# S5 tile loop: input buffers moved to the idle FFN activation tensors, four deep, and the table load split into two parts

A Trainium2 kernel in raw Bass, reviewed for correctness before it was run.

## The reference

~~~python
import math
import jax
import jax.numpy as jnp
from jax import lax
import numpy as np
D_MODEL = 1024
BATCH = 1
SEQ = 1024
DEPTH = 2
N_META = 16
HEAD_DIM = 128
HA = 4
HB = 4
DA = HA * HEAD_DIM
DB = HB * HEAD_DIM
CONV_WIDTH = 4
CHUNK = 64
Q_BLOCK = 128
W_IN_COLS = 4 * DA + 2 * HA + 3 * DB
SSM_WIDTH = D_MODEL
GROUP = 16
N_GROUPS = SSM_WIDTH // GROUP
STATE = 64
D_FF = int(math.ceil(8 * D_MODEL / 3 / 256)) * 256
N_EVEN = (DEPTH + 1) // 2
N_ODD = DEPTH // 2
EPS = 1e-6
kernel_name = "hybrid_deltanet_stickbreak_s5_trunk"
def rms_norm(x, w):
    xf = x.astype(jnp.float32)
    y = xf * lax.rsqrt(jnp.mean(xf * xf, axis=-1, keepdims=True) + EPS)
    return (y * w.astype(jnp.float32)).astype(x.dtype)
def gated_rms_norm(o, z, w):
    of = o.astype(jnp.float32)
    y = of * lax.rsqrt(jnp.mean(of * of, axis=-1, keepdims=True) + EPS) * w.astype(jnp.float32)
    return (y * jax.nn.silu(z.astype(jnp.float32))).astype(z.dtype)
def l2_normalize(t):
    return t * lax.rsqrt(jnp.sum(t * t, axis=-1, keepdims=True) + EPS)
def pad_seq(t, front, back):
    return jnp.pad(t, [(0, 0), (front, back)] + [(0, 0)] * (t.ndim - 2))
def causal_depthwise_conv(x, w):
    k_len = w.shape[0]
    return lax.conv_general_dilated(
        x, w[:, None, :], window_strides=(1,), padding=[(k_len - 1, 0)],
        dimension_numbers=("NWC", "WIO", "NWC"), feature_group_count=x.shape[-1])
def gated_delta_rule_chunked(q, k, v, g, beta):
    bsz, seq_len, n_h, dk = q.shape
    dv = v.shape[-1]
    n_chunks = seq_len // CHUNK
    def chunks(t):
        t = t.reshape((bsz, n_chunks, CHUNK, n_h) + t.shape[3:])
        return jnp.moveaxis(jnp.moveaxis(t, 1, 0), 3, 2)
    qc, kc, vc, gc, bc = chunks(q), chunks(k), chunks(v), chunks(g), chunks(beta)
    G = jnp.cumsum(gc, axis=-1)
    incl = jnp.tril(jnp.ones((CHUNK, CHUNK), dtype=bool))
    strict = jnp.tril(jnp.ones((CHUNK, CHUNK), dtype=bool), -1)
    diff = G[..., :, None] - G[..., None, :]
    decay = jnp.where(incl, jnp.exp(jnp.where(incl, diff, 0.0)), 0.0)
    kb = kc * bc[..., None]
    lower = jnp.where(strict, jnp.einsum("nbhid,nbhjd->nbhij", kb, kc) * decay, 0.0)
    eye = jnp.eye(CHUNK, dtype=lower.dtype)
    rhs = jnp.concatenate([vc * bc[..., None], kb * jnp.exp(G)[..., None]], axis=-1)
    sol = lax.linalg.triangular_solve(lower + eye, rhs, left_side=True, lower=True,
                                      unit_diagonal=True)
    u_c, w_c = sol[..., :dv], sol[..., dv:]
    qk = jnp.where(incl, jnp.einsum("nbhid,nbhjd->nbhij", qc, kc) * decay, 0.0)
    q_dec = qc * jnp.exp(G)[..., None]
    k_dec = kc * jnp.exp(G[..., -1:] - G)[..., None]
    g_last = jnp.exp(G[..., -1])
    def step(S, xs):
        qk_n, qd_n, kd_n, u_n, w_n, gl_n = xs
        v_new = u_n - jnp.einsum("bhck,bhkv->bhcv", w_n, S)
        o = jnp.einsum("bhck,bhkv->bhcv", qd_n, S) + jnp.einsum("bhij,bhjv->bhiv", qk_n, v_new)
        S = S * gl_n[..., None, None] + jnp.einsum("bhck,bhcv->bhkv", kd_n, v_new)
        return S, o
    S0 = jnp.zeros((bsz, n_h, dk, dv), dtype=qc.dtype)
    _, o = lax.scan(step, S0, (qk, q_dec, k_dec, u_c, w_c, g_last))
    o = jnp.moveaxis(jnp.moveaxis(o, 2, 3), 0, 1)
    return o.reshape(bsz, seq_len, n_h, dv)
def stick_breaking_attention(q, k, v):
    bsz, seq_len, n_h, dh = q.shape
    n_blocks = -(-seq_len // Q_BLOCK)
    lp = n_blocks * Q_BLOCK
    q, k, v = pad_seq(q, 0, lp - seq_len), pad_seq(k, 0, lp - seq_len), pad_seq(v, 0, lp - seq_len)
    scale = dh ** -0.5
    key_pos = jnp.arange(lp)
    def block(start):
        qb = lax.dynamic_slice_in_dim(q, start, Q_BLOCK, axis=1)
        z = jnp.einsum("bqhd,bkhd->bhqk", qb, k, preferred_element_type=jnp.float32) * scale
        causal = key_pos[None, :] < (start + jnp.arange(Q_BLOCK))[:, None]
        log_1m = jnp.where(causal, jax.nn.log_sigmoid(-z), 0.0)
        csum = jnp.cumsum(log_1m, axis=-1)
        log_w = jax.nn.log_sigmoid(z) + (csum[..., -1:] - csum)
        w = jnp.where(causal, jnp.exp(log_w), 0.0)
        return jnp.einsum("bhqk,bkhd->bqhd", w.astype(v.dtype), v)
    out = lax.map(block, jnp.arange(n_blocks) * Q_BLOCK)
    out = jnp.moveaxis(out, 0, 1).reshape(bsz, lp, n_h, dh)
    return out[:, :seq_len]
def deltanet_stickbreak_mixer(u, w_in, conv_w, a_log, dt_bias, out_norm, w_out):
    bsz, seq_len, _ = u.shape
    proj = u @ w_in
    qkv_a, z_a, b_a, a_a, qkv_b = jnp.split(
        proj, [3 * DA, 4 * DA, 4 * DA + HA, 4 * DA + 2 * HA], axis=-1)
    qkv_a = jax.nn.silu(causal_depthwise_conv(qkv_a, conv_w)).astype(jnp.float32)
    q_a, k_a, v_a = (t.reshape(bsz, seq_len, HA, HEAD_DIM) for t in jnp.split(qkv_a, 3, axis=-1))
    q_a = l2_normalize(q_a) * HEAD_DIM ** -0.5
    k_a = l2_normalize(k_a)
    beta = jax.nn.sigmoid(b_a.astype(jnp.float32))
    g = -jnp.exp(a_log.astype(jnp.float32)) * jax.nn.softplus(
        a_a.astype(jnp.float32) + dt_bias.astype(jnp.float32))
    front = CHUNK - N_META
    back = (-(seq_len + front)) % CHUNK
    o_a = gated_delta_rule_chunked(pad_seq(q_a, front, back), pad_seq(k_a, front, back),
                                   pad_seq(v_a, front, back), pad_seq(g, front, back),
                                   pad_seq(beta, front, back))[:, front:front + seq_len]
    o_a = gated_rms_norm(o_a, z_a.reshape(bsz, seq_len, HA, HEAD_DIM), out_norm)
    q_b, k_b, v_b = (t.reshape(bsz, seq_len, HB, HEAD_DIM) for t in jnp.split(qkv_b, 3, axis=-1))
    o_b = stick_breaking_attention(q_b, k_b, v_b)
    o = jnp.concatenate([o_a.reshape(bsz, seq_len, DA), o_b.reshape(bsz, seq_len, DB)], axis=-1)
    return o @ w_out
def s5_mixer(u, w_in, lam_re, lam_im, log_step, b_re, b_im, c_re, c_im, d_skip, w_glu):
    bsz, seq_len, _ = u.shape
    h = (u @ w_in).astype(jnp.float32)
    hg = h.reshape(bsz, seq_len, N_GROUPS, GROUP)
    lam_re = lam_re.astype(jnp.float32)
    lam_im = lam_im.astype(jnp.float32)
    dt = jnp.exp(log_step.astype(jnp.float32))[:, None]
    mag = jnp.exp(lam_re * dt)
    a_re = mag * jnp.cos(lam_im * dt)
    a_im = mag * jnp.sin(lam_im * dt)
    den = lam_re * lam_re + lam_im * lam_im
    f_re = ((a_re - 1.0) * lam_re + a_im * lam_im) / den
    f_im = (a_im * lam_re - (a_re - 1.0) * lam_im) / den
    b_re = b_re.astype(jnp.float32)
    b_im = b_im.astype(jnp.float32)
    bb_re = f_re[..., None] * b_re - f_im[..., None] * b_im
    bb_im = f_re[..., None] * b_im + f_im[..., None] * b_re
    bu_re = jnp.einsum("gpc,blgc->lbgp", bb_re, hg)
    bu_im = jnp.einsum("gpc,blgc->lbgp", bb_im, hg)
    a_re_l = jnp.broadcast_to(a_re, (seq_len, 1, N_GROUPS, STATE))
    a_im_l = jnp.broadcast_to(a_im, (seq_len, 1, N_GROUPS, STATE))
    def combine(e1, e2):
        ar1, ai1, br1, bi1 = e1
        ar2, ai2, br2, bi2 = e2
        return (ar1 * ar2 - ai1 * ai2, ar1 * ai2 + ai1 * ar2,
                ar2 * br1 - ai2 * bi1 + br2, ar2 * bi1 + ai2 * br1 + bi2)
    _, _, x_re, x_im = lax.associative_scan(combine, (a_re_l, a_im_l, bu_re, bu_im), axis=0)
    y = (jnp.einsum("gcp,lbgp->blgc", c_re.astype(jnp.float32), x_re)
         - jnp.einsum("gcp,lbgp->blgc", c_im.astype(jnp.float32), x_im))
    y = y.reshape(bsz, seq_len, SSM_WIDTH) + d_skip.astype(jnp.float32) * h
    y = jax.nn.gelu(y).astype(u.dtype)
    val, gate = jnp.split(y @ w_glu, 2, axis=-1)
    return val * jax.nn.sigmoid(gate)
def swiglu_ffn(x, w_gate, w_up, w_down):
    return (jax.nn.silu(x @ w_gate) * (x @ w_up)) @ w_down
def setup_inputs(seed: int = 0) -> dict:
    key = jax.random.key(seed)
    ks = jax.random.split(key, 32)
    f32 = jnp.float32
    def nrm(k, shape, scale):
        return jax.random.normal(k, shape, f32) * scale
    def gain(k, shape):
        return 1.0 + 0.02 * jax.random.normal(k, shape, f32)
    dt = jnp.exp(jax.random.uniform(ks[13], (N_EVEN, HA), f32, math.log(1e-3), math.log(1e-1)))
    lam_im0 = jnp.pi * jnp.arange(STATE, dtype=f32)
    return {
        "x": nrm(ks[0], (BATCH, SEQ, D_MODEL), 1.0),
        "meta_tokens": nrm(ks[1], (N_META, D_MODEL), 1.0),
        "norm_mix_pre": gain(ks[2], (DEPTH, D_MODEL)),
        "norm_mix_post": gain(ks[3], (DEPTH, D_MODEL)),
        "norm_ffn_pre": gain(ks[4], (DEPTH, D_MODEL)),
        "norm_ffn_post": gain(ks[5], (DEPTH, D_MODEL)),
        "ffn_w_gate": nrm(ks[6], (DEPTH, D_MODEL, D_FF), D_MODEL ** -0.5),
        "ffn_w_up": nrm(ks[7], (DEPTH, D_MODEL, D_FF), D_MODEL ** -0.5),
        "ffn_w_down": nrm(ks[8], (DEPTH, D_FF, D_MODEL), D_FF ** -0.5),
        "hyb_w_in": nrm(ks[9], (N_EVEN, D_MODEL, W_IN_COLS), D_MODEL ** -0.5),
        "hyb_conv_w": nrm(ks[10], (N_EVEN, CONV_WIDTH, 3 * DA), CONV_WIDTH ** -0.5),
        "dn_a_log": jnp.log(jax.random.uniform(ks[11], (N_EVEN, HA), f32, 1.0, 16.0)),
        "dn_dt_bias": dt + jnp.log(-jnp.expm1(-dt)),
        "dn_out_norm": gain(ks[12], (N_EVEN, HEAD_DIM)),
        "hyb_w_out": nrm(ks[14], (N_EVEN, DA + DB, D_MODEL), (DA + DB) ** -0.5),
        "ssm_w_in": nrm(ks[15], (N_ODD, D_MODEL, SSM_WIDTH), D_MODEL ** -0.5),
        "ssm_lambda_re": -0.5 + 0.01 * jax.random.normal(ks[16], (N_ODD, N_GROUPS, STATE), f32),
        "ssm_lambda_im": lam_im0 + 0.01 * jax.random.normal(ks[17], (N_ODD, N_GROUPS, STATE), f32),
        "ssm_log_step": jax.random.uniform(ks[18], (N_ODD, N_GROUPS), f32, math.log(1e-3), math.log(1e-1)),
        "ssm_b_re": nrm(ks[19], (N_ODD, N_GROUPS, STATE, GROUP), (2 * GROUP) ** -0.5),
        "ssm_b_im": nrm(ks[20], (N_ODD, N_GROUPS, STATE, GROUP), (2 * GROUP) ** -0.5),
        "ssm_c_re": nrm(ks[21], (N_ODD, N_GROUPS, GROUP, STATE), (2 * STATE) ** -0.5),
        "ssm_c_im": nrm(ks[22], (N_ODD, N_GROUPS, GROUP, STATE), (2 * STATE) ** -0.5),
        "ssm_d": nrm(ks[23], (N_ODD, SSM_WIDTH), 1.0),
        "ssm_w_glu": nrm(ks[24], (N_ODD, SSM_WIDTH, 2 * D_MODEL), SSM_WIDTH ** -0.5),
    }
def reference(x, meta_tokens, norm_mix_pre, norm_mix_post, norm_ffn_pre, norm_ffn_post,
              ffn_w_gate, ffn_w_up, ffn_w_down, hyb_w_in, hyb_conv_w, dn_a_log, dn_dt_bias,
              dn_out_norm, hyb_w_out, ssm_w_in, ssm_lambda_re, ssm_lambda_im, ssm_log_step,
              ssm_b_re, ssm_b_im, ssm_c_re, ssm_c_im, ssm_d, ssm_w_glu):
    bsz = x.shape[0]
    meta = jnp.broadcast_to(meta_tokens[None].astype(x.dtype), (bsz, N_META, x.shape[-1]))
    h = jnp.concatenate([meta, x], axis=1)
    for i in range(DEPTH):
        j = i // 2
        hn = rms_norm(h, norm_mix_pre[i])
        if i % 2 == 0:
            m = deltanet_stickbreak_mixer(hn, hyb_w_in[j], hyb_conv_w[j], dn_a_log[j],
                                          dn_dt_bias[j], dn_out_norm[j], hyb_w_out[j])
        else:
            m = s5_mixer(hn, ssm_w_in[j], ssm_lambda_re[j], ssm_lambda_im[j], ssm_log_step[j],
                         ssm_b_re[j], ssm_b_im[j], ssm_c_re[j], ssm_c_im[j], ssm_d[j], ssm_w_glu[j])
        h = h + rms_norm(m.astype(h.dtype), norm_mix_post[i])
        hn = rms_norm(h, norm_ffn_pre[i])
        f = swiglu_ffn(hn, ffn_w_gate[i], ffn_w_up[i], ffn_w_down[i])
        h = h + rms_norm(f, norm_ffn_post[i])
    return h[:, N_META:]
_drawn_inputs = setup_inputs
def setup_inputs(seed=0):
    import zlib
    import numpy as np
    out = dict(_drawn_inputs(seed))
    spreads = {}
    factors = {'norm_mix_post': 2.724,
     'norm_ffn_post': 3.451,
     'dn_out_norm': 5.081,
     'ssm_lambda_re': 200.0,
     'ssm_lambda_im': 30.296,
     'ssm_log_step': 33.28,
     'ssm_b_re': 41.288,
     'ssm_b_im': 41.872,
     'ssm_c_re': 41.576,
     'ssm_c_im': 41.632}
    for name, (base, spread) in spreads.items():
        noise = np.random.default_rng([zlib.crc32(name.encode()), seed]).standard_normal(out[name].shape)
        drawn = base * np.exp(spread * noise) if base else spread * noise
        out[name] = jnp.asarray(drawn.astype(out[name].dtype))
    for name, factor in factors.items():
        out[name] = (out[name] * factor).astype(out[name].dtype)
    return out
~~~

## The kernel before

This version passed the check below.

Parts that the change does not touch are left out, as marked.

~~~python
from contextlib import ExitStack
import numpy as np
import concourse.bass as bass
from concourse import mybir
F32 = mybir.dt.float32
F32R = mybir.dt.float32r
I32 = mybir.dt.int32
ALU = mybir.AluOpType
ACT = mybir.ActivationFunctionType
P = 128
N_META, SEQ, D = 16, 1024, 1024
T = N_META + SEQ
KT = D // P
HEADS = 4
HD = 128
EPS = 1e-6
D_FF = 2816
PAIRS = D_FF // (2 * P)
CUTS = [(0, 352), (352, 344), (696, 344)]
LATE_CUTS = [(N_META, 352 - N_META), (352, 344), (696, 344)]
HALF_CUTS = [(0, 176), (176, 176), (352, 172), (524, 172), (696, 172), (868, 172)]
CW = 352
BLOCKS = (T + P - 1) // P
TAIL = T - (BLOCKS - 1) * P
T_ROWS = BLOCKS * P
FRONT = T_ROWS - T
DQ, DK, DV, DZ, SQ, SK, SV = 0, 4, 8, 12, 16, 20, 24
N_PROJ = 28
FIRST_FILLED = 20
FILL_STEPS = 2
G_CH, STATE, CH = 16, 64, 8
N_GROUPS = D // G_CH
S_PAIRS = N_GROUPS // 2
NJ = T // CH
NY = SEQ // CH
FIRST_Y = NJ - NY
QP = 4
GPT = 8
SLOTS = 6
STREAM = [
# ... lines 41 to 50 left out
N_SLABS = sum(n * len(s) for _, n, s in STREAM)
(MIX_PRE, MIX_POST, FFN_PRE, FFN_POST), W_CONV, W_ONORM, A_LOG, DT_BIAS = (
    [0, 16, 32, 48], 64, 112, 113, 114)
N_SMALL = 115
C_ID, C_ONES, C_INCL, C_LEVEL, C_SEL, C_STRICT, C_SHIFT = [P * i for i in (0, 1, 2, 3, 10, 18, 19)]
N_CONST = P * 21
N_CONST_USED = P * 18
LEVELS = 7
HB = P // 2
S_LRE, S_LIM, S_LOG, S_BRE, S_BIM, S_CRE, S_CIM, S_D = 0, 32, 64, 96, 608, 1120, 1632, 2144
N_S5 = S_D + N_GROUPS
S5_EARLY_AT = 11100
TOEPLITZ_LAG = PAIRS - KT
B_BC, B_PHB, B_PHA, B_PR, B_MAG8, B_D = 0, 256, 384, 456, 528, 532
N_TAB = 540
A_WIN, A_PH, A_M8, A_WOUT = 0, 1024, 2176, 2696
A_TOEPLITZ = 3720
N_SET_A, N_SET, N_SET_ALL = 2696, 3720, A_TOEPLITZ + GPT * P
LAGS = 2 * CH - 1
TWO_PI_A = 6.28125
TWO_PI_B = float(np.float32(0.00193500518798828125))
TWO_PI_C = float(2 * np.pi - TWO_PI_A - TWO_PI_B)
GROUPS_BEFORE = {"gates": 0, "in_proj": 6, "w_out_a": 90, "w_out_b": 96, "ssm_in": 114, "glu_a": 138, "glu_b": 150}
# ... lines 74 to 76 left out
V_AT = 4
HEAD_GROUPS = [(i + 4) // 4 for i in range(BLOCKS)]
def value_group(hd):
    return 0 if hd == 0 else hd * 3 + (hd - 1) * sum(HEAD_GROUPS) + sum(HEAD_GROUPS[0:V_AT + 1])
def turn_group(g):
    hd, i = divmod(g, BLOCKS)
    return 3 + hd * (3 + sum(HEAD_GROUPS)) + sum(HEAD_GROUPS[0:i]) + (3 if i > V_AT and hd < HEADS - 1 else 0)
GATE_DVE = 3
BUILD_MARKS = 27
# ... lines 86 to 122 left out
DN_WORDS = 16 * 512 + 12
# ... lines 124 to 139 left out
LEVELS_OF = [4] + [LEVELS] * (BLOCKS - 1)
# ... lines 141 to 163 left out
class Places:
    def __init__(self, carve, at):
        self.carve, self.at, self.z = carve, at, {}
    def put(self, name, *shape, n=1):
        size = int(np.prod(shape))
        views = [self.carve(self.at + i * size, *shape) for i in range(n)]
        self.at += n * size
        self.z[name] = views[0] if n == 1 else views
def s5_tables(carve, at):
    p = Places(carve, at)
    p.put("par", N_S5)
    for x in ("dt", "lr", "mag", "mag8", "ang", "sin", "half", "cos", "are", "den", "fre", "fim", "ta", "tb", "turns"):
        p.put(x, S_PAIRS)
    p.z["turns"] = p.z["turns"].bitcast(I32)
    p.put("pw", CH + 1, S_PAIRS, n=2)
    p.put("pr", S_PAIRS, CH + 1, n=2)
    p.put("ph_b", S_PAIRS, 16, n=2)
    p.put("ph_a", S_PAIRS, 9, n=2)
    p.put("tmp", S_PAIRS * G_CH, n=2)
    p.put("prod", S_PAIRS * G_CH)
    return p.z
def s5_build_views(carve, at):
    p = Places(carve, at)
    p.put("set", N_SET)
    p.put("tab", N_TAB)
    p.put("m", QP, P, n=2)
    p.put("tmp", QP * 144, n=2)
    p.put("cc", QP, 2, G_CH, n=2)
    p.put("k", P)
    p.put("dd", GPT, G_CH)
    assert p.at <= at + 3 * KT * CW
    z = p.z
    z["win"] = [carve(at + A_WIN + i * QP * P, QP, P) for i in range(2)]
    z["ph"] = [carve(at + A_PH + i * QP * 144, QP, 144) for i in range(2)]
    z["m8"] = carve(at + A_M8, QP, NJ)
    z["wout"] = [carve(at + A_WOUT + i * QP * P, QP, P) for i in range(2)]
    return z
def s5_views(carve):
    p = Places(carve, 0)
    p.put("y", GPT, NY)
    p.put("yh", SEQ)
    p.put("yg", SEQ)
    assert p.at <= 4 * T
    p.at = 4 * T
    p.put("a", N_SET_A, n=2)
    p.put("b", N_SET_ALL - N_SET_A, n=2)
    p.put("u", GPT, NJ, n=2)
    at = p.at
    p.put("rot", QP, NJ, n=4)
    p.put("x", QP, NJ + 1, n=2)
    z = p.z
    z["rot_pairs"] = [carve(at + 2 * QP * NJ * i, 2, QP, NJ) for i in range(2)]
    z["x_pair"] = carve(at + 4 * QP * NJ, 2, QP, NJ + 1)
    z["sets"] = []
    for s in range(2):
        at = 4 * T + N_SET_A * s
        w = 4 * T + 2 * N_SET_A + (N_SET_ALL - N_SET_A) * s
        z["sets"].append({
            "win": [carve(at + A_WIN + i * QP * P, QP, P) for i in range(2)],
            "ph": [carve(at + A_PH + i * QP * 144, QP, 144) for i in range(2)],
            "m8": carve(at + A_M8, QP, NJ),
            "wout": [carve(w + i * QP * P, QP, P) for i in range(2)],
            "t": carve(w + 2 * QP * P, GPT, P), "u": z["u"][s]})
    return z
def stream_uses(name, key):
    n = 0
    for phase, count, slots in STREAM:
        if phase == name:
            return n
        n += count * sum(1 for s in slots if key(s))
    return n
def first_slab(name):
    return stream_uses(name, lambda s: True)
def slots_of(name):
    return next((n, s) for phase, n, s in STREAM if phase == name)
def trunk(nc, xT, wstream, small_in, const_in, s5_in, outT):
    with ExitStack() as ctx:
        def sb(name, shape, dt=F32):
            return ctx.enter_context(nc.sbuf_tensor(name, shape, dt))
        def sem(name):
            return ctx.enter_context(nc.semaphore(name))
        resid = [nc.dram_tensor(f"resid{i}", (P, KT, T), F32, kind="Internal").ap() for i in range(3)]
        proj = nc.dram_tensor("proj", (N_PROJ, P, T_ROWS), F32, kind="Internal").ap()
        s5_u = nc.dram_tensor("s5_u", (KT, CH, P, NJ), F32, kind="Internal").ap()
        s5_y = nc.dram_tensor("s5_y", (KT, P, GPT * NY), F32, kind="Internal").ap()
        s5_tab = nc.dram_tensor("s5_tab", (P, KT + 1, N_TAB), F32, kind="Internal").ap()
        s5_set = nc.dram_tensor("s5_set", (KT, P, N_SET_ALL), F32, kind="Internal").ap()
        s5_k = nc.dram_tensor("s5_k", (G_CH, KT, GPT, LAGS * G_CH), F32, kind="Internal").ap()
        x_hi = sb("x_hi", [P, KT, T], F32R)
        x_lo = sb("x_lo", [P, KT, T], F32R)
        with ExitStack() as shared:
            place = lambda name, size: shared.enter_context(nc.sbuf_tensor(name, [P, size], F32))
# ... lines 256 to 260 left out
            filled_out = [x[:, 0:T] for x in spare_slots]
        act_hi = sb("act_hi", [P, 2, T], F32R)
        act_lo = sb("act_lo", [P, 2, T], F32R)
        w_hi = sb("w_hi", [P, SLOTS, 1024], F32R)
        w_lo = sb("w_lo", [P, SLOTS, 1024], F32R)
# ... lines 266 to 268 left out
        AREA = 19264
        area = sb("area", [P, AREA])
        def carve(at, *shape):
            n = int(np.prod(shape))
            assert at + n <= AREA, (at, n)
            v = area[:, at:at + n]
            if len(shape) == 2:
                v = v.rearrange("p (a b) -> p a b", a=shape[0])
            if len(shape) == 3:
                v = v.rearrange("p (a b c) -> p a b c", a=shape[0], b=shape[1])
            return v
        psum = ctx.enter_context(nc.psum_tensor("psum", [P, 8, 512], F32))
# ... lines 281 to 326 left out
            "ks", "rhs", "vn", "vn_sb", "o", "kdv", "state", "o_scale", "o_norm", "o_t", "o_gated", "o_hi", "out")}
        sk = {k: sem("sb_" + k) for k in (
            "loaded0", "loaded1", "neg", "z", "stay", "beta", "w", "w_t", "wt_sb", "o", "o_hi", "o_lo")}
        gu_done = sem("gu_done")
        silu_done = sem("silu_done")
        act_f32 = sem("act_f32")
        act_high = sem("act_high")
        act_ready = sem("act_ready")
        down_done = sem("down_done")
        down_free = sem("down_free")
        u_stored = [sem(f"u_stored{i}") for i in range(4)]
        u_moved = [sem(f"u_moved{i}") for i in range(3)]
        s5 = {k: sem("s5_" + k) for k in (
            "params", "act", "angles", "tables", "tab_stored", "t_stored",
            "tab_loaded", "m", "win_t", "win", "k", "k_sb", "k_stored", "set_stored",
            "a_loaded0", "a_loaded1", "b_loaded0", "b_loaded1", "u_loaded0", "u_loaded1",
            "v", "v_read", "x", "y", "y_sb", "y_stored", "y_loaded", "gelu", "hi", "lo")}
        acc = carve(0, KT, T)
        A1 = KT * T
        nv = norm_views(carve, A1)
        norm_sums = bank[7]
        first_h = [nv["h"][0], nv["h"][1], carve(3 * T_ROWS, KT, 344)]
        halves_of = lambda x: [x[:, 4 * i:4 * i + 4] for i in range(2)]
        sq_halves = halves_of(nv["sq"])
        first_sq = [sq_halves, [carve(3 * T_ROWS + KT * 344, 4, 344), carve(A1 + 3 * KT * CW, 4, 344)], sq_halves]
        first_sums = [bank[7], bank[6], bank[7]]
        DOWN_BANKS = 3
        def glu_bank(t, v):
            return bank[6 + v] if t == 2 else bank[2 * (t % 3) + v]
        def sums_of(r, c):
            return first_sums[c] if r == 0 else bank[0] if (r, c) == (4, 2) else norm_sums
        def resid_parts(r, c):
            return [slice(0, 4), slice(4, 8)] if (r, c) == (4, 2) else [slice(0, KT)]
        def acc_complete(r, c, half):
            if r == 1:
# ... lines 362 to 370 left out
        def last_reader(name, i, slot):
            if name.startswith("ffn"):
                turn = int(name[3:]) * PAIRS + i
                return (gu_done, turn * 6 + slot // 2 + 5) if slot < 4 else (down_done, turn * 24 + 25)
            if name == "gates":
                return group_done, len(HALF_CUTS)
            if name == "ssm_in":
                return group_done, GROUPS_BEFORE[name] + (3 * slot + 15 if i else 8 + slot + 1)
            if name == "w_out_b" or (name == "glu_b" and i == 1):
                return group_done, GROUPS_BEFORE[name] + i * 18 + 12 + slot + 1
            at = GROUPS_BEFORE[name] + i * 12
            return group_done, at + (6 * (slot // 2) + 6 if name[:3] == "glu" else 3 * slot + 3)
        def split_value(name, i, j):
            return first_slab(name) + i * len(slots_of(name)[1]) + j + 3
        block = ctx.enter_context(nc.Block())
        @block.sync
        def _(sp):
            z = s5_views(carve)
            def load_set(m, s):
                sp.dma_start(z["a"][s], s5_set[m][:, 0:N_SET_A]).then_inc(s5[f"a_loaded{s}"], 16)
            def load_out_weights(m, s):
                sp.dma_start(z["b"][s], s5_set[m][:, N_SET_A:N_SET_ALL]).then_inc(s5[f"b_loaded{s}"], 16)
            def load_u(m, s):
                sp.dma_start(z["u"][s].rearrange("p g j -> p (g j)"),
                             s5_u[m].rearrange("t (c g) j -> (t c) (g j)", g=GPT)).then_inc(s5[f"u_loaded{s}"], 16)
            def load_y(m):
                sp.wait_ge(s5["y_stored"], 16 * (m + 2))
                sp.wait_ge(s5["gelu"], m + 1)
                sp.dma_start(z["yh"].rearrange("p (r j) -> p r j", r=CH),
                             s5_y[m].rearrange("(r c) (g j) -> (c g) r j", r=CH, g=GPT)
                             ).then_inc(s5["y_loaded"], 16)
            def copy_toeplitz(m):
                sp.wait_ge(s5["k_stored"], (m + 2) * (16 * CH))
                for t in range(CH):
                    sp.dma_start(s5_set[m][t * G_CH:t * G_CH + G_CH, A_TOEPLITZ:N_SET_ALL].rearrange("c (g w) -> c g w", g=GPT),
                                 s5_k[:, m, :, t * G_CH:t * G_CH + P]).then_inc(s5["t_stored"], 16)
            def s5_first_loads(m):
                load_set(m, m)
                load_out_weights(m, m)
                sp.wait_ge(u_stored[m], 16 * 4)
                load_u(m, m)
            def s5_tile(m):
                s = m % 2
                if m + 2 < KT:
                    sp.wait_ge(s5["x"], m + 1)
                    load_set(m + 2, s)
                if m:
                    load_y(m - 1)
                if m + 2 < KT:
                    sp.wait_ge(s5["y"], m + 1)
                    if m + 2 < 4:
                        sp.wait_ge(u_stored[m + 2], 16 * 4)
                    else:
                        for h in range(3 * (m - 2), 3 * (m - 2) + 3):
                            sp.wait_ge(u_moved[h % 3], 16 * (h // 3 + 1))
                    load_u(m + 2, s)
                    load_out_weights(m + 2, s)
            sp.dma_start(const[:, 0:2 * P], const_in[:, 0:2 * P]).then_inc(params_loaded, 16)
            sp.dma_start(small[:], small_in).then_inc(params_loaded, 16)
            for c in (1, 2):
                a, n = CUTS[c]
                sp.dma_start(first_h[c][:, :, 0:n], xT[:, :, a:a + n]).then_inc(first_loaded[c], 16)
            for at, end in ((C_INCL, C_LEVEL), (C_SEL, N_CONST_USED)):
                sp.dma_start(const[:, at:end], const_in[:, at:end]).then_inc(zeros_written, 16)
            masks = lambda x: x.rearrange("p (l c) -> p l c", c=P)
            for half, r in enumerate(half_rows):
                cols = slice(HB * half, HB * half + HB)
                at, end = C_LEVEL, C_LEVEL + P * (LEVELS - 1)
                sp.dma_start(masks(const[r, at:end])[:, :, 0:HB], masks(const_in[r, at:end])[:, :, cols]
                             ).then_inc(zeros_written, 16)
                sp.dma_start(const[r, end:end + HB], const_in[r, C_ID:C_ID + P][:, cols]).then_inc(zeros_written, 16)
            def by_channel(name, slab):
                return slab.rearrange("(g c) w -> c g w", g=GPT) if name[0:3] == "glu" else slab
            for name, count, slots in STREAM:
                base = first_slab(name)
                def load(i, name=name, slots=slots, base=base, js=range(SLOTS)):
                    for j, slot in list(enumerate(slots))[js.start:js.stop]:
                        n = base + i * len(slots) + j
                        sp.wait_ge(split_done, n + 1)
                        sp.dma_start(stage[:, slot % 2, :], by_channel(name, wstream[n])
                                     ).then_inc(stage_loaded[slot % 2], 16)
                if name == "ssm_in":
                    load(0)
                    load(1, js=range(0, 2))
                    sp.sem_inc(s5["gelu"], 1)
                    sp.wait_ge(x_ready, 9)
                    sp.wait_ge(s5["set_stored"], 16 * KT + 16)
                    sp.wait_ge(s5["t_stored"], 16 * CH * KT)
                    s5_first_loads(0)
                    load(1, js=range(2, 4))
                    s5_first_loads(1)
                elif name == "glu_a":
                    load(0, js=range(0, 2))
                    s5_tile(0)
                    load(0, js=range(2, 4))
                    for m in range(1, KT):
                        s5_tile(m)
                    load_y(KT - 1)
                elif count == 1:
                    load(0)
                elif count == 2:
                    load(0)
                    load(1)
                elif name == "ffn0":
                    with sp.Fori(0, TOEPLITZ_LAG) as i:
                        load(i)
                    sp.wait_ge(zeros_written, 16 * 11)
                    with sp.Fori(TOEPLITZ_LAG, count) as i:
                        load(i)
                        copy_toeplitz(i - TOEPLITZ_LAG)
                else:
                    with sp.Fori(0, count) as i:
                        load(i)
        @block.gpsimd
        def _(pool):
# ... lines 486 to 488 left out
            def split(name, slots, i, before):
                for j, slot in enumerate(slots):
                    h = slot % 2
                    same = [s for s in slots if s % 2 == h]
                    use = stream_uses(name, lambda s: s % 2 == h) + i * len(same) + same.index(slot)
                    n = first_slab(name) + i * len(slots) + j
                    pool.wait_ge(stage_loaded[h], (use + 1) * 16)
                    if before is not None:
# ... lines 497 to 500 left out
                    if name == "ssm_in":
                        per_block = lambda w: w.rearrange("p (k c g) -> p k c g", c=G_CH, g=GPT)
                        src = stage[:, h, :].rearrange("p (k g c) -> p k c g", c=G_CH, g=GPT)
                        ones_block = ones.rearrange("p (a c g) -> p a c g", a=1, c=G_CH).to_broadcast([P, KT, G_CH, GPT])
                    else:
                        src, ones_block = per_block(stage[:, h, :]), all_ones
# ... lines 507 to 522 left out
        def _(pe):
            mm = pe.matmul
            def gemm(out, slot, k, xk, cut, first, last, hi=x_hi, lo=x_lo):
                a, n = cut
                wk = slice(k * P, k * P + P)
                mm(out[:, 0:n], w_hi[:, slot, wk], hi[:, xk, a:a + n], start=first, stop=False)
                mm(out[:, 0:n], w_hi[:, slot, wk], lo[:, xk, a:a + n], start=False, stop=False)
                return mm(out[:, 0:n], w_lo[:, slot, wk], hi[:, xk, a:a + n], start=False, stop=last)
            def tile_groups(name, i, group0, cuts=CUTS, x_from=None):
                _, slots = slots_of(name)
                for j, slot in enumerate(slots):
                    pe.wait_ge(split_done, split_value(name, i, j))
                    for c, cut in enumerate(cuts):
                        g = group0 + (i * len(slots) + j) * len(cuts) + c
                        b = bank[(j * len(cuts) + c) % 6]
                        pe.wait_ge(group_free, g + 1)
                        if x_from is not None and j == 0:
                            pe.wait_ge(x_ready, x_from(c))
                        for k in range(KT):
                            last = gemm(b, slot, k, k, cut, k == 0, k == KT - 1)
                        last.then_inc(group_done, 1)
            def cut_groups(name, i, group0, c, js):
                _, slots = slots_of(name)
                for j in js:
                    pe.wait_ge(split_done, split_value(name, i, j))
                    pe.wait_ge(group_free, group0 + len(slots) * c + j + 1)
                    for k in range(KT):
                        last = gemm(bank[j], slots[j], k, k, CUTS[c], k == 0, k == KT - 1)
# ... lines 551 to 560 left out
            def norm_sum(r, c, m):
# ... lines 562 to 564 left out
                if r == 0:
                    if c == 2:
                        pe.wait_ge(nm_normed, 1)
                elif r == 4 and c == 2:
                    pe.wait_ge(act_f32, 12 * PAIRS + 1)
                elif r == 4 and c:
                    pe.wait_ge(nm_resid, 3 * (r - 1) + c)
                elif r and not m:
                    pe.wait_ge(nm_normed, 3 * r + c)
                for k in range(KT):
# ... lines 575 to 578 left out
            zb = s5_build_views(carve, A1)
            def build_turn(m, part):
                if part == 0:
                    pe.wait_ge(s5["m"], m + 1)
                pe.wait_ge(s5["win"], 2 * m + part + 1)
                for q in range(QP):
                    last = pe.transpose(bank[7][:, q * P:q * P + P], zb["m"][part][:, q, :], ident)
                last.then_inc(s5["win_t"], 1)
            def build_k(m):
                pe.wait_ge(s5["win"], 2 * m + 3)
                for q in range(QP):
                    o = bank[7][:, q * 2 * G_CH:(q + 1) * 2 * G_CH]
                    mm(o, zb["m"][0][:, q, :], zb["cc"][0][:, q, :, :], start=True, stop=False)
                    last = mm(o, zb["m"][1][:, q, :], zb["cc"][1][:, q, :, :], start=False, stop=True)
                last.then_inc(s5["k"], 1)
            def ffn(layer, r):
# ... lines 595 to 792 left out
            def dn_vn(n):
# ... lines 794 to 796 left out
                heads(lambda h, hs: mm(b_s1[:, hs], w["u"][:, hs], w["vt"][:, hs], start=True, stop=True)).then_inc(dn["vn"], 1)
            def dn_o(n, part):
                w = v[n % 2]
                if part == 0:
# ... lines 801 to 827 left out
            def fill(gap):
                at = 3 * KT + FILL_STEPS * (gap - 1)
                if gap > 0 and at < (N_PROJ - FIRST_FILLED) * 3 * KT:
                    in_proj_steps(at, FILL_STEPS)
            pe.wait_ge(cols_ready, 1)
# ... lines 833 to 873 left out
            def sb_scores(g):
# ... lines 875 to 880 left out
                for a in range(0, nk, 512):
# ... lines 882 to 886 left out
                    if d < a + m:
                        last = mm(z[0:nq, d - a:m], ident[:, 0:nq], sv["neg"][:, d - q0:a + m - q0], start=False, stop=True)
                last.then_inc(sk["z"], 1)
            def sb_turn(g):
# ... lines 891 to 915 left out
            for g in range(HEADS * BLOCKS):
# ... lines 917 to 919 left out
                sb_out(g)
                if g % BLOCKS == V_AT and g // BLOCKS < HEADS - 1:
                    sb_values(g // BLOCKS + 1)
            pe.wait_ge(dn["out"], 2)
# ... lines 924 to 953 left out
            ssm_piece(0, 0, (0, 1))
            norm_sum(2, 1, 1)
            ssm_piece(0, 0, (2,))
            norm_sum(2, 2, 0)
            ssm_piece(0, 0, (3,))
            pe.wait_ge(x_ready, 8)
            ssm_piece(0, 1, (0, 1, 2))
            norm_sum(2, 2, 1)
            ssm_piece(0, 1, (3,))
            pe.wait_ge(x_ready, 9)
            ssm_piece(0, 2)
            z = s5_views(carve)
            def s5_states(m):
                s, turn = m % 2, m // 2
                w = z["sets"][s]
                pe.wait_ge(s5[f"a_loaded{s}"], 16 * (turn + 1))
                pe.wait_ge(s5[f"u_loaded{s}"], (turn + 1) * 16)
                pe.wait_ge(s5["v_read"], m + 1)
                for part in range(2):
                    for q in range(QP):
                        for b in range(2):
                            r = slice(STATE * b, STATE * b + STATE)
                            o = bank[q][r, part * NJ:part * NJ + NJ]
                            last = mm(o, w["win"][part][:, q, r], w["u"][:, 2 * q + b, :], start=True, stop=True)
                last.then_inc(s5["v"], 1)
            def s5_outputs(m):
                s, turn = m % 2, m // 2
                w = z["sets"][s]
                half = [slice(STATE * b, STATE * b + STATE) for b in range(2)]
                pe.wait_ge(s5[f"b_loaded{s}"], (turn + 1) * 16)
                pe.wait_ge(s5["y_sb"], m + 1)
                js = slice(FIRST_Y, NJ)
                for q in range(QP):
                    o = [bank[4 + b][:, q * NY:q * NY + NY] for b in range(2)]
                    for b in range(2):
                        mm(o[b], w["t"][:, 2 * q + b, :], w["u"][:, 2 * q + b, js], start=True, stop=False)
                    if q == 0:
                        pe.wait_ge(s5["x"], m + 1)
                    for b in range(2):
                        mm(o[b], w["wout"][0][half[b], q, :], z["x"][0][half[b], q, js], start=False, stop=False)
                    for b in range(2):
                        last = mm(o[b], w["wout"][1][half[b], q, :], z["x"][1][half[b], q, js], start=False, stop=True)
                last.then_inc(s5["y"], 1)
            def glu_steps(items, ks):
                for t in items:
                    for v in range(2):
                        j = 2 * (t // 3) + v
                        if ks.start == 0:
                            pe.wait_ge(split_done, split_value("glu_a", 0, j))
                        for k in ks:
                            pe.wait_ge(s5["lo"], k + 1)
# ... lines 1005 to 1041 left out
            for c in range(3):
                for pair in range(3):
                    item = 15 + 3 * c + pair
                    if c and pair == 2:
                        glu_groups("glu_b", 1, item, pair, c, (0,))
                        norm_sum(3, c - 1, 1)
                        glu_groups("glu_b", 1, item, pair, c, (1,))
                    else:
                        glu_groups("glu_b", 1, item, pair, c)
                    if c and pair == 0:
                        norm_sum(3, c - 1, 0)
            ffn(1, 3)
        @block.scalar
        def _(act):
            A = nc.scalar.activation
# ... lines 1057 to 1060 left out
            def norm_load(r, c):
                a, n = cuts_of(r)[c]
                if r == 4 and c == 2:
                    act.wait_ge(nm_stored[0], 16 * 7)
                elif r == 0:
# ... lines 1066 to 1071 left out
            def norm_square(r, c, m):
# ... lines 1073 to 1079 left out
                x = first_h[c][:, :, 0:n] if r == 0 else nv["h"][c % 2][:, :, 0:n] if m else acc[:, :, a:a + n]
                if r == 0 and c == 2:
                    act.wait_ge(nm_sum, 1)
                elif r:
                    act.wait_ge(nm_sum, e)
                for half in range(2):
                    ks = slice(4 * half, 4 * half + 4)
                    if r and not m:
                        act.wait_ge(*acc_complete(r, c, half))
                    A(sq[half][:, :, 0:n], x[:, ks], ACT.Square).then_inc(nm_square, 1)
# ... lines 1090 to 1098 left out
            def norm_store(r, c):
                a, n = cuts_of(r)[c]
                o = a - N_META if r == 4 else a
                for part, ks in enumerate(resid_parts(r, c)):
                    act.wait_ge(nm_resid, 3 * (r - 1) + c + 1 + part)
                    act.dma_start(stream_out[r][:, ks, o:o + n], nv["h"][c % 2][:, ks, 0:n]
                                  ).then_inc(nm_stored[c % 2], 16)
# ... lines 1106 to 1116 left out
            for i in range(4):
                act.sem_inc(u_stored[i], 16)
            norm_square(0, 0, 1)
            norm_square(0, 1, 1)
# ... lines 1121 to 1434 left out
            def w_out_a():
                for s in range(2):
                    for c, (a, n) in enumerate(CUTS):
                        act.wait_ge(group_done, GROUPS_BEFORE["w_out_a"] + 3 * s + c + 1)
                        A(acc[:, s, a:a + n], bank[3 * s + c][:, 0:n], ACT.Copy).then_inc(group_free, 1)
            def w_out_b(c, js):
                a, n = CUTS[c]
                for j in js:
# ... lines 1443 to 1469 left out
            def ffn(layer, r):
                base = layer * PAIRS
                gate, f = ffn_views(carve)
                def step(i, st, first=False):
                    a, n = cuts_of(r)[st // 2]
                    at = (base + i) * 6 + st
# ... lines 1476 to 1479 left out
                    if not first:
                        act.wait_ge(down_done, (base + i - 1) * 24 + 8 * (st // 2 + 1) + 1)
                    A(act_hi[:, st % 2, a:a + n], f[st % 2][:, 0:n], ACT.Copy).then_inc(act_high, 1)
                end = PAIRS - 1
                zb = s5_build_views(carve, A1)
                def load_tab(m):
                    act.dma_start(zb["tab"], s5_tab[:, m, :]).then_inc(s5["tab_loaded"], 16)
                def build_win(m, part):
                    act.wait_ge(s5["win_t"], 2 * m + part + 1)
                    if part == 0:
                        act.wait_ge(s5["set_stored"], 16 * m + 16)
                    A(zb["win"][part].rearrange("p q s -> p (q s)"), bank[7], ACT.Copy).then_inc(s5["win"], 1)
                def store_build(m):
                    act.wait_ge(s5["k_sb"], m + 1)
                    act.wait_ge(s5["win"], 2 * m + 3)
                    act.dma_start(s5_set[m][:, 0:N_SET], zb["set"]).then_inc(s5["set_stored"], 16)
                    for t in range(CH):
                        act.dma_start(s5_k[:, m, :, t * G_CH:t * G_CH + G_CH],
# ... lines 1498 to 1566 left out
            z = s5_views(carve)
            def ssm_evac(i, c, js):
                a, n = CUTS[c]
                for j in js:
# ... lines 1571 to 1577 left out
                    act.dma_start(s5_u[j][:, :, a // CH:(a + n) // CH].rearrange("s c j -> c s j"), ut
                                  ).then_inc(u_stored[j], 16)
            def ssm_late_evac(hs):
                for h in hs:
# ... lines 1582 to 1585 left out
                    if h > 2:
                        act.wait_ge(u_moved[h % 3], 16 * (h // 3))
                    act.wait_ge(group_done, g + 1)
                    A(ut.rearrange("p s j -> p j s"), bank[6 + h % 2][:, 0:n].rearrange("p (j s) -> p j s", s=CH),
                      ACT.Copy).then_inc(group_free, 1)
                    act.wait_ge(group_free, 6 + g + 1)
                    act.dma_start(s5_u[4 + j][:, :, a // CH:(a + n) // CH].rearrange("s c j -> c s j"), ut
                                  ).then_inc(u_moved[h % 3], 16)
            ssm_evac(0, 0, (0, 1))
            norm_root(2, 1, 1)
# ... lines 1596 to 1628 left out
            for i in range(4):
                act.wait_ge(u_stored[i], 16 * 4)
            s5_out(0)
            ssm_late_evac(range(5, 7))
# ... lines 1633 to 1681 left out
        def _(dve):
            V = nc.vector
# ... lines 1684 to 1772 left out
            tt = lambda o, a, b, op: ch(V.tensor_tensor(o, a, b, op))
            def cmul(ore, oim, are, aim, bre, bim, t0, t1, conj=False):
                ch.sync()
                tt(t0, aim, bim, mul)
# ... lines 1777 to 2108 left out
            def ffn(layer, r):
                base = layer * PAIRS
                gate, f = ffn_views(carve)
                def step(i, st):
# ... lines 2113 to 2117 left out
                    dve.wait_ge(act_high, at + 1)
                    V.tensor_tensor(act_lo[:, st % 2, a:a + n], f[st % 2][:, 0:n],
                                    act_hi[:, st % 2, a:a + n].bitcast(F32), sub).then_inc(act_ready, 1)
                def add_down(i, c, first=False):
                    a, n = cuts_of(r)[c]
                    for m in range(KT):
# ... lines 2124 to 2218 left out
            def build_phases(m):
                o4 = lambda x: x.rearrange("p q (a b) -> p q a b", b=16)
                cmul(o4(zb["ph"][0]), o4(zb["ph"][1]), by_a[0], by_a[1], by_b[0], by_b[1], t576[0], t576[1])
                ch(V.tensor_copy(zb["m8"], tab[:, B_MAG8:B_MAG8 + QP].rearrange("p (q o) -> p q o", o=1)
                                 .to_broadcast([P, QP, NJ])))
                d3 = tab[:, B_D:B_D + GPT].rearrange("p (g c) -> p g c", c=1).to_broadcast([P, GPT, G_CH])
                lag0 = ident[:, P - G_CH:P].rearrange("p (g c) -> p g c", g=1).to_broadcast([P, GPT, G_CH])
                tt(zb["dd"], d3, lag0, mul)
                ch.sync()
# ... lines 2228 to 2237 left out
            norm_low(2, 1)
            norm_pre(2, 2)
            norm_low(2, 2)
            z = s5_views(carve)
            for part in range(2):
                ch(V.memset(z["x"][part][:, :, 0:1], 0.0))
            ch.sync()
            def s5_scan(m):
                w, rot = z["sets"][m % 2], z["rot"]
                f_re, f_im = (x[:, :, 0:NJ] for x in w["ph"])
                v = psum[:, 0:QP, 0:2 * NJ].rearrange("p q (c j) -> p q c j", c=2)
                turned, summed = z["rot_pairs"]
                by_pair = lambda x: x.rearrange("p c q j -> p q c j")
                flat = lambda x: x.rearrange("p q j -> p (q j)")
                flat2 = lambda x: x.rearrange("p c q j -> p (c q j)")
                dve.wait_ge(s5["v"], m + 1)
                tt(by_pair(turned), f_re.rearrange("p q (c j) -> p q c j", c=1).to_broadcast([P, QP, 2, NJ]), v, mul)
                tt(rot[2], f_im, v[:, :, 1, :], mul)
                ch(V.scalar_tensor_tensor(out=rot[3], in0=f_im, scalar=-1.0, in1=v[:, :, 0, :], op0=mul, op1=mul))
                ch.sync()
                dve.sem_inc(s5["v_read"], 1)
                tt(flat2(turned), flat2(turned), flat2(summed), add)
                ch.sync()
                for part in range(2):
                    ch(V.tensor_tensor_scan(flat(rot[2 + part]), flat(w["m8"]), flat(rot[part]), 0.0, mul, add))
                ch.sync()
                x = z["x_pair"][:, :, :, 1:NJ + 1]
                if m:
                    dve.wait_ge(s5["y"], m)
                tt(x, f_re.rearrange("p (c q) j -> p c q j", c=1).to_broadcast([P, 2, QP, NJ]), summed, mul)
                ch(V.scalar_tensor_tensor(out=rot[0], in0=f_im, scalar=-1.0, in1=rot[3], op0=mul, op1=mul))
                tt(rot[1], f_im, rot[2], mul)
# ... lines 2270 to 2274 left out
            LOWS_BEHIND = {4: (0, 1), 5: (2, 3), 6: (4,), 7: (5, 6, 7)}
# ... lines 2276 to 2305 left out
def kernel(**inputs):
# ... lines 2307 to 2366 left out
    arrays = {k: np.ascontiguousarray(a) for k, a in arrays.items()}
    nc = bacc.Bacc("TRN2", target_bir_lowering=False, num_devices=1, dynamic_dma_scratch_size=1024)
    aps = [nc.dram_tensor(k, a.shape, F32, kind="ExternalInput").ap() for k, a in arrays.items()]
    out = nc.dram_tensor("outT", (P, KT, SEQ), F32, kind="ExternalOutput").ap()
# ... lines 2371 to 2375 left out
~~~

## The change

The change lets the S5 tile loop prefetch further ahead. The per-tile input `u` leaves the carved area and takes four buffers in `act_hi` and `act_lo`, which hold FFN activations and are idle between the two FFN layers. The first table block is split so that `load_win` can refill once the state matmuls are done, while `load_phases` still waits for the scan. TensorE then waits only for the window weights and `u`, and VectorE waits for the phases itself.

~~~diff
--- before.py
+++ after.py
@@ -206,9 +206,8 @@
     assert p.at <= 4 * T
     p.at = 4 * T
     p.put("a", N_SET_A, n=2)
     p.put("b", N_SET_ALL - N_SET_A, n=2)
-    p.put("u", GPT, NJ, n=2)
     at = p.at
     p.put("rot", QP, NJ, n=4)
     p.put("x", QP, NJ + 1, n=2)
     z = p.z
@@ -222,9 +221,9 @@
             "win": [carve(at + A_WIN + i * QP * P, QP, P) for i in range(2)],
             "ph": [carve(at + A_PH + i * QP * 144, QP, 144) for i in range(2)],
             "m8": carve(at + A_M8, QP, NJ),
             "wout": [carve(w + i * QP * P, QP, P) for i in range(2)],
-            "t": carve(w + 2 * QP * P, GPT, P), "u": z["u"][s]})
+            "t": carve(w + 2 * QP * P, GPT, P)})
     return z
 def stream_uses(name, key):
     n = 0
     for phase, count, slots in STREAM:
@@ -338,12 +337,15 @@
         u_moved = [sem(f"u_moved{i}") for i in range(3)]
         s5 = {k: sem("s5_" + k) for k in (
             "params", "act", "angles", "tables", "tab_stored", "t_stored",
             "tab_loaded", "m", "win_t", "win", "k", "k_sb", "k_stored", "set_stored",
-            "a_loaded0", "a_loaded1", "b_loaded0", "b_loaded1", "u_loaded0", "u_loaded1",
+            "win_loaded0", "win_loaded1", "a_loaded0", "a_loaded1", "b_loaded0", "b_loaded1",
+            "u_loaded0", "u_loaded1", "u_loaded2", "u_loaded3",
             "v", "v_read", "x", "y", "y_sb", "y_stored", "y_loaded", "gelu", "hi", "lo")}
         acc = carve(0, KT, T)
         A1 = KT * T
+        s5_u_in = [x[:, i, :].bitcast(F32).rearrange("p (g j) -> p g j", g=GPT) for x in (act_hi, act_lo) for i in range(2)]
+        U_BUFS = len(s5_u_in)
         nv = norm_views(carve, A1)
         norm_sums = bank[7]
         first_h = [nv["h"][0], nv["h"][1], carve(3 * T_ROWS, KT, 344)]
         halves_of = lambda x: [x[:, 4 * i:4 * i + 4] for i in range(2)]
@@ -385,15 +387,26 @@
         block = ctx.enter_context(nc.Block())
         @block.sync
         def _(sp):
             z = s5_views(carve)
-            def load_set(m, s):
-                sp.dma_start(z["a"][s], s5_set[m][:, 0:N_SET_A]).then_inc(s5[f"a_loaded{s}"], 16)
+            def load_win(m):
+                s = m % 2
+                sp.dma_start(z["a"][s][:, A_WIN:A_PH], s5_set[m][:, A_WIN:A_PH]).then_inc(s5[f"win_loaded{s}"], 16)
+            def load_phases(m):
+                s = m % 2
+                sp.dma_start(z["a"][s][:, A_PH:N_SET_A], s5_set[m][:, A_PH:N_SET_A]).then_inc(s5[f"a_loaded{s}"], 16)
             def load_out_weights(m, s):
                 sp.dma_start(z["b"][s], s5_set[m][:, N_SET_A:N_SET_ALL]).then_inc(s5[f"b_loaded{s}"], 16)
-            def load_u(m, s):
-                sp.dma_start(z["u"][s].rearrange("p g j -> p (g j)"),
-                             s5_u[m].rearrange("t (c g) j -> (t c) (g j)", g=GPT)).then_inc(s5[f"u_loaded{s}"], 16)
+            def load_u(m):
+                if m >= U_BUFS:
+                    sp.wait_ge(s5["y"], m - U_BUFS + 1)
+                if m < 4:
+                    sp.wait_ge(u_stored[m], 16 * 4)
+                else:
+                    for h in range(3 * (m - 4), 3 * (m - 4) + 3):
+                        sp.wait_ge(u_moved[h % 3], 16 * (h // 3 + 1))
+                sp.dma_start(s5_u_in[m % U_BUFS].rearrange("p g j -> p (g j)"),
+                             s5_u[m].rearrange("t (c g) j -> (t c) (g j)", g=GPT)).then_inc(s5[f"u_loaded{m % U_BUFS}"], 16)
             def load_y(m):
                 sp.wait_ge(s5["y_stored"], 16 * (m + 2))
                 sp.wait_ge(s5["gelu"], m + 1)
                 sp.dma_start(z["yh"].rearrange("p (r j) -> p r j", r=CH),
@@ -404,27 +417,25 @@
                 for t in range(CH):
                     sp.dma_start(s5_set[m][t * G_CH:t * G_CH + G_CH, A_TOEPLITZ:N_SET_ALL].rearrange("c (g w) -> c g w", g=GPT),
                                  s5_k[:, m, :, t * G_CH:t * G_CH + P]).then_inc(s5["t_stored"], 16)
             def s5_first_loads(m):
-                load_set(m, m)
+                load_win(m)
+                load_phases(m)
                 load_out_weights(m, m)
-                sp.wait_ge(u_stored[m], 16 * 4)
-                load_u(m, m)
+                load_u(m)
             def s5_tile(m):
                 s = m % 2
                 if m + 2 < KT:
+                    sp.wait_ge(s5["v"], m + 1)
+                    load_win(m + 2)
                     sp.wait_ge(s5["x"], m + 1)
-                    load_set(m + 2, s)
+                    load_phases(m + 2)
                 if m:
                     load_y(m - 1)
+                if m and m + 3 < KT:
+                    load_u(m + 3)
                 if m + 2 < KT:
                     sp.wait_ge(s5["y"], m + 1)
-                    if m + 2 < 4:
-                        sp.wait_ge(u_stored[m + 2], 16 * 4)
-                    else:
-                        for h in range(3 * (m - 2), 3 * (m - 2) + 3):
-                            sp.wait_ge(u_moved[h % 3], 16 * (h // 3 + 1))
-                    load_u(m + 2, s)
                     load_out_weights(m + 2, s)
             sp.dma_start(const[:, 0:2 * P], const_in[:, 0:2 * P]).then_inc(params_loaded, 16)
             sp.dma_start(small[:], small_in).then_inc(params_loaded, 16)
             for c in (1, 2):
@@ -458,8 +469,10 @@
                     sp.wait_ge(s5["t_stored"], 16 * CH * KT)
                     s5_first_loads(0)
                     load(1, js=range(2, 4))
                     s5_first_loads(1)
+                    load_u(2)
+                    load_u(3)
                 elif name == "glu_a":
                     load(0, js=range(0, 2))
                     s5_tile(0)
                     load(0, js=range(2, 4))
@@ -965,17 +978,17 @@
             z = s5_views(carve)
             def s5_states(m):
                 s, turn = m % 2, m // 2
                 w = z["sets"][s]
-                pe.wait_ge(s5[f"a_loaded{s}"], 16 * (turn + 1))
-                pe.wait_ge(s5[f"u_loaded{s}"], (turn + 1) * 16)
+                pe.wait_ge(s5[f"win_loaded{s}"], 16 * (turn + 1))
+                pe.wait_ge(s5[f"u_loaded{m % U_BUFS}"], (m // U_BUFS + 1) * 16)
                 pe.wait_ge(s5["v_read"], m + 1)
                 for part in range(2):
                     for q in range(QP):
                         for b in range(2):
                             r = slice(STATE * b, STATE * b + STATE)
                             o = bank[q][r, part * NJ:part * NJ + NJ]
-                            last = mm(o, w["win"][part][:, q, r], w["u"][:, 2 * q + b, :], start=True, stop=True)
+                            last = mm(o, w["win"][part][:, q, r], s5_u_in[m % U_BUFS][:, 2 * q + b, :], start=True, stop=True)
                 last.then_inc(s5["v"], 1)
             def s5_outputs(m):
                 s, turn = m % 2, m // 2
                 w = z["sets"][s]
@@ -985,9 +998,9 @@
                 js = slice(FIRST_Y, NJ)
                 for q in range(QP):
                     o = [bank[4 + b][:, q * NY:q * NY + NY] for b in range(2)]
                     for b in range(2):
-                        mm(o[b], w["t"][:, 2 * q + b, :], w["u"][:, 2 * q + b, js], start=True, stop=False)
+                        mm(o[b], w["t"][:, 2 * q + b, :], s5_u_in[m % U_BUFS][:, 2 * q + b, js], start=True, stop=False)
                     if q == 0:
                         pe.wait_ge(s5["x"], m + 1)
                     for b in range(2):
                         mm(o[b], w["wout"][0][half[b], q, :], z["x"][0][half[b], q, js], start=False, stop=False)
@@ -2249,8 +2262,9 @@
                 turned, summed = z["rot_pairs"]
                 by_pair = lambda x: x.rearrange("p c q j -> p q c j")
                 flat = lambda x: x.rearrange("p q j -> p (q j)")
                 flat2 = lambda x: x.rearrange("p c q j -> p (c q j)")
+                dve.wait_ge(s5[f"a_loaded{m % 2}"], 16 * (m // 2 + 1))
                 dve.wait_ge(s5["v"], m + 1)
                 tt(by_pair(turned), f_re.rearrange("p q (c j) -> p q c j", c=1).to_broadcast([P, QP, 2, NJ]), v, mul)
                 tt(rot[2], f_im, v[:, :, 1, :], mul)
                 ch(V.scalar_tensor_tensor(out=rot[3], in0=f_im, scalar=-1.0, in1=v[:, :, 0, :], op0=mul, op1=mul))
~~~

## The check

The check is the build for the chip, then a run in the instruction-level simulator with its race detector on. The run must end, and the outputs must be finite and agree with the reference within bounds. The ways it can end:

A. it passes
B. a data race: two accesses to the same memory (SBUF, PSUM or DRAM) that nothing orders, a PSUM bank conflict among them
C. a semaphore race: a wait that different increments can meet, or an increment or clear that is not ordered with a wait and can change what the wait sees
D. deadlock or hang: instructions wait on each other for ever, whether the build finds the cycle, the simulator stops, or the run times out
E. NaN or inf turns up in an output or on the way
F. wrong values: finite, but they differ from the reference by more than the check allows
G. a read of memory that was never written or still holds another tile's data, or an access out of bounds
H. the build refuses the kernel: no space, an operand or instruction that the hardware rules do not allow, or a check of the builder such as low-precision accumulation
I. the chip stops the program with an error

## The review, before the run

**Shapes and layout.** One slice `x[:, i, :]` holds T = 1040 words, and GPT*NJ = 8*130 = 1040. The F32 bitcast keeps both the DMA and the matmul in float32.

With `u` gone, `rot` moves to area words 13648..15728 and `x` to 15728..16776. `rot_pairs` and `x_pair` use the same `at`, so they follow. The split at A_PH = 1024 separates `win` (0..1024) from `ph` and `m8` (1024..2696) with no overlap.

**`u` buffers, reuse.** `load_u(m)` for m >= 4 waits `s5["y"] >= m - 3`, which is the end of outputs(m-4). That is the last read of the buffer, since states(m-4) precedes it on TensorE. `u_loaded{m % 4}` receives 16 per load and TensorE waits `(m // U_BUFS + 1) * 16`. The second load on a semaphore is issued only after the first was consumed.

Loads 0 to 3 come from the first loads and loads 4 to 7 from tiles 1 to 4, so each is issued exactly once.

**`u` buffers, entry and exit.** The first write follows `sp.wait_ge(x_ready, 9)`, which needs every down matmul of FFN 0. FFN 1 writes `act_hi` on ScalarE after `s5_out(7)`, hence after outputs(7). `act_lo` follows through `act_high`. Both ends are ordered.

**Window weights.** Only states(m) reads them, and `load_win(m + 2)` waits `v >= m + 1`. `win_loaded` counts 16 per turn against `16 * (turn + 1)`.

**Phases.** VectorE is the visible reader. It now waits `a_loaded` directly, and the reload still waits `x >= m + 1`.

**DRAM.** `s5_u[m]` keeps its guards: `u_stored[m] >= 64`, or three `u_moved` waits at `16 * (h // 3 + 1)`.

**Deadlock.** `load_u(2)` and `load_u(3)` wait for early stores that need only weights already loaded. `load_u(4)` needs late pieces 0 to 2, apparently evacuated before `s5_out(0)`. `load_u(5)` needs piece 5, evacuated right after `s5_out(0)`.

`load_u(7)` now sits in tile 4, before `load_y(4)`, and needs pieces 9 to 11. At two pieces per tile, as `range(5, 7)` suggests, piece 11 follows `s5_out(3)`. ScalarE can reach that point with what SyncE has already issued. The rest of this schedule is not shown.

**Area aliases.** New `rot` covers exactly the words of the old `u`, which DMA wrote after `x_ready` 9. VectorE writes `rot` only after `v >= 1`, which includes that wait.

New `x` covers the old `rot[0]`, `rot[1]` and eight words of `rot[2]`. Its column-0 memset is not behind `v`; it follows `norm_low(2, 2)` and lands in the norm buffers' range. The norm sum has been read by then, and the residual stores must already be ordered for the old loads over that range to have passed.

Afterwards, norm 3 reuses these words. ScalarE is past `y >= 8` there, which covers `x` and the last scan.

**Least trusted.** The place is the claim that all of `act_hi` and `act_lo` is idle. The late evacuation's `ut` stays in use after `s5_out(0)`, and its definition is not shown. Old S5 views filled words 4160..18856, so `ut` lives below, in constants, in a weight slot or in these tensors.

If `ut` were in `act_hi` or `act_lo`, the new loads would race with it. The early `ut` fits words 0..4T, because ScalarE waits for all four `u_stored` before writing `y`. A builder rule on float32 writes into a tensor later used as float32r is a smaller worry.

**Numerics.** The arithmetic is the same and in the same order.

Chances: A 64%, B 14%, C 2%, D 6%, E 1%, F 3%, G 2%, H 7%, I 1%.

Forecast: A

## The result

The version passed the check. It also gave the right result on a Trainium2 chip.

## Why

The run ended with outputs inside the bounds and no race reported. A chip run was right too. The orderings below rest on printed lines, except where noted. No variant was run, so each slip named is marked "not run".

**`u` in `act_hi` and `act_lo`, first write.** In the `ssm_in` phase SyncE runs `sp.wait_ge(x_ready, 9)` before any `load_u`. The review takes that count to need every down matmul of FFN 0, so those matmuls have finished reading the activations.

**Last read.** In TensorE's code `ffn(1, 3)` comes after all S5 matmuls. ScalarE and VectorE refill the two tensors from its results. The Trainium skill, "TensorE: Matmul & The Clock Gate", says matmuls complete in program order, so S5 has finished reading `u` by then.

**Reuse inside the loop.** `load_u(4)` to `load_u(7)` are issued in tiles 1 to 4. Each waits `s5["y"] >= m - U_BUFS + 1`, that is 1, 2, 3 and 4. The wait `sp.wait_ge(s5["y"], m + 1)` at the end of the previous tile has already reached the same value, so two lines protect the buffer.

**Four loads in flight.** The first four loads are issued without waiting for one another. Each has its own semaphore: `u_loaded{m % U_BUFS}` counts to 16 for tiles 0 to 3 and to 32 for tiles 4 to 7. With only two semaphores kept, loads 0 and 2 would share a count. The Trainium skill, "DMA: Bandwidth & Descriptors", explains that two DMAs in flight on one semaphore can satisfy a wait together before either has fully landed (not run).

**Split table block.** TensorE once waited for the whole block, and `v` carried that order to VectorE. Of this block TensorE now waits only on `win_loaded`, so from tile 2 on `v` says nothing of the phases. The line `dve.wait_ge(s5[f"a_loaded{m % 2}"], 16 * (m // 2 + 1))` restores the order. Without it VectorE would, from tile 2 on, read `ph` and `m8` with nothing in the printed code ordering them after the DMA (not run).

The refills differ for the same reason. `load_win(m + 2)` waits `v >= m + 1`, because only the state matmuls read `win`. `load_phases(m + 2)` keeps `x >= m + 1`, because the scan reads `ph` until it writes `x`. Refilling both behind `v` could overwrite phases still in use (not run).

**Dtype.** `act_hi` and `act_lo` are F32R, and `s5_u_in` uses `.bitcast(F32)`. The same DMA page says a float32r destination always casts, and a casting DMA must be issued from GpSimd. Without the bitcast the SyncE load would break that rule (not run).

**Moved area words.** `rot` now starts at word 13648 and `x` at 15728, ending at 16776. VectorE writes `rot` only after `v >= 1`, which follows the `u` load and so `x_ready` 9. The column-0 memset of `x` follows `norm_low(2, 2)` in VectorE's code. The norm buffers' layout is in lines left out; the check reported no race there.

**Progress.** `load_u(7)` in tile 4 waits for pieces 9 to 11, and SyncE issues `load_y(4)` only in tile 5. Had ScalarE needed `load_y(4)` before evacuating piece 11, neither could advance (not run). The run ended, so ScalarE does not.

**Not settled.** The location of the late evacuation's `ut`, ScalarE's full S5 order and `norm_views` are left out. The check reported no conflict there; which lines prevent one is not shown. No timing is given, so the gain in overlap is unknown.

## On a chip

A simulator pass tries one set of DMA and engine timings, while on a chip a transfer's engines finish independently (the Trainium skill, "DMA: Bandwidth & Descriptors"). Here the result states that a Trainium2 run was right; nothing shown says how many runs were made.

## The review in hindsight

The forecast was right. Two steps decided it. The first counted `load_u` through all eight tiles against `u_loaded` and `y`. The second saw that VectorE is the phases' reader and "now waits `a_loaded` directly", which closes the gap opened when TensorE's wait moved to `win_loaded`.

The largest share of doubt, 14% on a race, went to `ut`, whose definition is left out; it could not be closed from the printed code.

One step there was incomplete. "Old S5 views filled words 4160..18856, so `ut` lives below, in constants, in a weight slot or in these tensors" skips the top of the area. `AREA = 19264` leaves 408 words above 18856. A late piece is up to 352 words wide, since three pieces make up the 1040 columns of a tile (`CUTS`), so one piece would fit there but not the three that `u_moved[h % 3]` lets be in flight. The list was therefore not strictly exhaustive, though the omitted words could not hold three such pieces.

The review also did not note that the `y` wait inside `load_u` is already met by the previous tile's closing wait, so that wait is redundant as the loop stands.

## What to carry to other kernels

When one load is split into parts with separate semaphores, list every engine that reads each part; a reader that was covered through another engine's wait may now need its own. Each part's refill must wait for the last reader of that part. When prefetch grows deeper, give each buffer in flight its own semaphore, since two DMAs on one count can satisfy a wait together. When a buffer is borrowed from another phase, find the line that ends the owner's last read and the line that keeps its next write behind the borrower.
